# A change to a kernel

A Trainium2 kernel in Tile. Each change is traced through the code before it is run; then its result is given, and at the end why.

## The inputs

From the reference program:

~~~python
D_MODEL = 1024
BATCH = 1
SEQ = 1024
DEPTH = 2
N_HEADS = D_MODEL // 128
QK_NOPE_DIM = 64
QK_ROPE_DIM = 32
QK_HEAD_DIM = QK_NOPE_DIM + QK_ROPE_DIM
V_HEAD_DIM = 64
ATTN_WIDTH = N_HEADS * V_HEAD_DIM
Q_LORA_RANK = D_MODEL // 4
KV_LORA_RANK = D_MODEL // 4
ROPE_THETA = 10000.0
Q_BLOCK = 128
FOURIER_WIDTH = D_MODEL // 2
FOURIER_GROUP_DIM = 128
N_FOURIER_GROUPS = FOURIER_WIDTH // FOURIER_GROUP_DIM
N_BRANCHES = 2
NORM_EPS = 1e-6
IN_WIDTH = (Q_LORA_RANK + KV_LORA_RANK + QK_ROPE_DIM + ATTN_WIDTH
            + 2 * FOURIER_WIDTH + N_BRANCHES * D_MODEL)
kernel_name = "hybrid_mla_fourier_gated_encoder"
_drawn_inputs = setup_inputs
def setup_inputs(seed: int = 0) -> dict:
    key = jax.random.key(seed)
    ks = jax.random.split(key, 14)
    L, D = DEPTH, D_MODEL
    def nrm(k, shape, fan_in):
        return jax.random.normal(k, shape, jnp.float32) * fan_in ** -0.5
    def gain(k, shape):
        return 1.0 + 0.05 * jax.random.normal(k, shape, jnp.float32)
    return {
        "x": jax.random.normal(ks[0], (BATCH, SEQ, D), jnp.float32),
        "norm_g": gain(ks[1], (L, D)),
        "w_in": nrm(ks[2], (L, D, IN_WIDTH), D),
        "q_latent_g": gain(ks[3], (L, Q_LORA_RANK)),
        "kv_latent_g": gain(ks[4], (L, KV_LORA_RANK)),
        "w_uq": nrm(ks[5], (L, Q_LORA_RANK, N_HEADS * QK_HEAD_DIM), Q_LORA_RANK),
        "w_ukv": nrm(ks[6], (L, KV_LORA_RANK, N_HEADS * (QK_NOPE_DIM + V_HEAD_DIM)), KV_LORA_RANK),
        "q_head_g": gain(ks[7], (L, QK_HEAD_DIM)),
        "k_head_g": gain(ks[8], (L, QK_HEAD_DIM)),
        "w_attn_proj": nrm(ks[9], (L, ATTN_WIDTH, D), ATTN_WIDTH),
        "w_fourier_proj": nrm(ks[10], (L, FOURIER_WIDTH, D), FOURIER_WIDTH),
        "b_merge": 0.1 * jax.random.normal(ks[11], (L, N_BRANCHES, D), jnp.float32),
        "w_out": nrm(ks[12], (L, D, D), D) * (2 * DEPTH) ** -0.5,
    }
def setup_inputs(seed=0):
    import zlib
    import numpy as np
    out = dict(_drawn_inputs(seed))
    spreads = {}
    factors = {'norm_g': 4.523,
     'q_latent_g': 8.0,
     'kv_latent_g': 8.0,
     'w_uq': 3.629,
     'w_ukv': 3.277,
     'q_head_g': 8.0,
     'k_head_g': 8.0,
     'w_attn_proj': 3.274,
     'b_merge': 8.0}
    for name, (base, spread) in spreads.items():
        noise = np.random.default_rng([zlib.crc32(name.encode()), seed]).standard_normal(out[name].shape)
        drawn = base * np.exp(spread * noise) if base else spread * noise
        out[name] = __import__('jax').numpy.asarray(drawn.astype(out[name].dtype))
    for name, factor in factors.items():
        out[name] = (out[name] * factor).astype(out[name].dtype)
    return out
~~~

## The kernel

This version passes the check below. Parts that the changes do not touch are left out, as marked.

~~~python
from contextlib import ExitStack
import numpy as np
import concourse.bacc as bacc
import concourse.bass as bass
import concourse.tile as tile
from concourse import mybir
from concourse.bass_utils import run_bass_kernel_spmd
from concourse.masks import make_identity
F32 = mybir.dt.float32
F32R = mybir.dt.float32r
AF = mybir.ActivationFunctionType
ALU = mybir.AluOpType
AX = mybir.AxisListType
L, D, S, P = 2, 1024, 1024, 128
H, NOPE, ROPE, DK, DV = 8, 64, 32, 96, 64
KD = D // P
ST = S // P
NG = 4
EPS = 1e-6
CW = 544
KV = 2 * DV + ROPE
# ... lines 22 to 35 stand in the diff
    return ap.bitcast(F32)
class Trunk:
    def __init__(self, ctx, tc, io):
        self.tc, self.nc, self.io = tc, tc.nc, io
        nc = self.nc
# ... lines 41 to 47 stand in the diff
        d = lambda name, shape: self.dram.tile(shape, F32, name=name)
# ... lines 49 to 54 stand in the diff
        self.kv_d = d("kv_d", [P, ST, H, KV])
        self.filler = None
        self.first = {}
        c = self.const
        self.rb = c.tile([P, S], F32, name="rb")
        make_identity(nc, self.rb[:, 0:P])
        self.identr = c.tile([P, P], F32R, name="identr")
        nc.vector.tensor_copy(self.identr, self.rb[:, 0:P])
        self.ident = f(self.identr)
        self.ones = c.tile([P, 1], F32, name="ones")
        nc.vector.memset(self.ones, 1.0)
        warm = c.tile([P, 1], F32, name="warm")
# ... lines 67 to 69 left out
        self.ng = c.tile([P, L, KD], F32, name="ng")
        nc.sync.dma_start(self.ng, io["norm_g"].rearrange("l p k -> p l k"))
        self.r = c.tile([P, ST], F32, name="r")
    def constants(self):
        nc, io, c = self.nc, self.io, self.const
# ... lines 75 to 78 left out
        self.bm = c.tile([P, L, 2, KD], F32, name="bm")
# ... lines 80 to 88 left out
        self.cs = c.tile([P, 2, ST, 16], F32, name="cs")
        nc.sync.dma_start(self.cs, io["rope"].rearrange("j p t d -> p j t d"))
    def psum(self, name, tr=1, fl=3):
        self.tr_n, self.fl_n, self.attn = tr, fl, tr == 2
        if self.ps_ctx is not None:
            self.ps_ctx.close()
        self.ps_ctx = ExitStack()
        self.ps = self.ps_ctx.enter_context(self.tc.tile_pool(name=name, bufs=2, space=bass.MemoryType.PSUM))
    def mm_ps(self, name):
        return self.ps.tile([P, 1024], F32, tag="mm", name=name)
    def tr_ps(self, name):
        return self.ps.tile([P, 512], F32, tag="tr", bufs=self.tr_n, name=name)
    def pv_ps(self, name):
        if not self.attn:
            return self.fl_ps(name)
        return self.ps.tile([P, 512], F32, tag="pv", bufs=1, name=name)
    def fl_ps(self, name):
        return self.ps.tile([P, 512], F32, tag="fl", bufs=self.fl_n, name=name)
    def stage(self, src, name):
        t = self.io_p.tile([P, S], F32, tag="st", name=name)
        if src is not None:
            self.nc.sync.dma_start(t, src)
        return t
    def split_pool(self, src, hi, lo):
        nc = self.nc
        nc.gpsimd.tensor_scalar(hi, src, 1.0, 1.0, op0=ALU.mult, op1=ALU.mult)
        nc.gpsimd.tensor_tensor(lo, src, f(hi), op=ALU.subtract)
    def split_fast(self, src, hi, lo):
# ... lines 117 to 138 stand in the diff
            nc.vector.tensor_tensor(lo[:, k:k + step, :], r, f(hi[:, k:k + step, :]), op=ALU.subtract)
        return hi, lo
    def mm3(self, out, pairs):
        n = len(pairs)
        for i, (ah, al, bh, bl) in enumerate(pairs):
            self.nc.tensor.matmul(out, ah, bh, start=(i == 0), stop=False)
# ... lines 145 to 158 stand in the diff
            nc.scalar.activation(hi, ps, AF.Copy)
            nc.vector.tensor_tensor(lo, ps, f(hi), op=ALU.subtract)
        else:
            nc.scalar.activation(hi, ps, AF.Copy, scale=scale)
            nc.vector.scalar_tensor_tensor(lo, ps, scale, f(hi), op0=ALU.mult, op1=ALU.subtract)
    def rstd(self, out, ss, n):
        nc = self.nc
        nc.vector.tensor_scalar(ss, ss, 1.0 / n, EPS, op0=ALU.mult, op1=ALU.add)
        w = 1
        for d in out.shape[1:]:
            w *= d
        nc.gpsimd.tensor_tensor(out, ss, self.mhalf[:, :w], op=ALU.pow)
    def fill(self, n=1):
        for _ in range(n):
            if self.filler is not None:
                next(self.filler, None)
    def feed(self, l, t, xt, pool, xg):
# ... lines 176 to 194 left out
    def bcast(self):
        nc = self.nc
        for c in range(2):
            tp = self.tr_ps(f"rb{c}")
# ... lines 199 to 202 left out
    def tables(self, pool):
# ... lines 204 to 206 left out
        nc.gpsimd.dma_start(t, self.io["tables"])
        alt = pool.tile([1, 1, 258], F32R, name="t_alt")
        nc.gpsimd.dma_start(alt[:, 0, :], self.io["alt"][0])
        out, at = {"alt": alt}, 0
        for n, c in w.items():
            out[n] = t[:, :, at:at + c]
            at += c
        return out
    def u_products(self, l, i, xg, feed=None):
        nc = self.nc
        if i == 0:
            ab, dc = self.mm_ps("ab"), self.mm_ps("dc")
# ... lines 219 to 225 stand in the diff
                k = 2 * kp + kk
                if feed:
# ... lines 228 to 244 stand in the diff
        mult, add, sub = ALU.mult, ALU.add, ALU.subtract
        for i in range(2):
            banks = self.first.pop("banks", None) or self.u_products(l, i, xg)
            if i == 1:
                self.bcast()
            t = lambda j, n: fp.tile([P, 512], F32, tag=f"h{j}", name=f"{n}{i}")
            r = [self.r[:, 2 * j + i:2 * j + i + 1] for j in range(4)]
            V = nc.vector
            a, b, e, e2 = t(0, "ua"), t(1, "ub"), t(2, "ue"), t(3, "ue2")
            nc.scalar.activation(a, banks[0], AF.Copy, scale=r[0])
            nc.scalar.activation(b, banks[1], AF.Copy, scale=r[1])
            V.scalar_tensor_tensor(e, banks[2], r[2], a, op0=mult, op1=add)
            V.scalar_tensor_tensor(a, banks[2], r[2], a, op0=mult, op1=sub)
            V.scalar_tensor_tensor(e2, banks[3], r[3], b, op0=mult, op1=add)
            V.scalar_tensor_tensor(b, banks[3], r[3], b, op0=mult, op1=sub)
# ... lines 260 to 271 left out
            for g in range(NG):
                hi, lo = [self.part(fold, g, j)[:, :, i, :] for j in range(2)]
# ... lines 274 to 278 left out
    def fourier(self, g, fold, T, pool, mid):
        nc = self.nc
        add, sub = ALU.add, ALU.subtract
        V = nc.vector
        fh, fl = [self.part(fold, g, j) for j in range(2)]
        def pos(out, kind, tab, extra=False):
# ... lines 285 to 288 left out
            for i in range(2):
                ah, al = fh[:, kind, i, :], fl[:, kind, i, :]
# ... lines 291 to 293 left out
        A = [pool.tile([P, 2, 2, P], F32R, tag=f"h{j}", name=f"A{j}_{g}") for j in range(2)]
        B = [pool.tile([P, 2, 2, P], F32R, tag=f"h{j + 2}", name=f"B{j}_{g}") for j in range(2)]
# ... lines 296 to 309 left out
    def channels(self, g, AB, T, pool, mid):
        nc = self.nc
        add, sub = ALU.add, ALU.subtract
        V = nc.vector
        A, B = AB
# ... lines 315 to 325 left out
        F = pool.tile([P, S], F32, tag="F", bufs=2, name=f"F{g}")
# ... lines 327 to 329 left out
    def gate(self, g, F, z, mid, gF):
        nc = self.nc
        V = nc.vector
        V.tensor_copy(mid[3][:, g, :], z[:, 512:1024:256])
        V.tensor_tensor(F, F, z, op=ALU.mult)
# ... lines 335 to 337 left out
    def middle(self, m_ps, pool, mid, gF):
        nc = self.nc
        V = nc.vector
# ... lines 341 to 343 left out
        V.tensor_tensor(G, G, mid[3], op=ALU.mult)
        for g in range(NG):
            hi, lo = [gF[g][:, j, 512:1024:256] for j in range(2)]
            nc.scalar.activation(hi, G[:, g], AF.Copy)
            V.tensor_tensor(lo, G[:, g], f(hi), op=ALU.subtract)
    def phase_a(self, l, xg, fp, gF):
        nc, io = self.nc, self.io
        mult = ALU.mult
        T = None
        fold = [self.slot(f"fold{g}") for g in range(NG)]
        mid = [fp.tile([P, NG], F32R, name=f"mid{j}") for j in range(2)]
        mid += [fp.tile([P, NG], F32, name="mid2"), fp.tile([P, NG, 2], F32, name="mid3")]
        def make_z(g):
            ps = self.fm(self.wtile(io["w_fm"][l, ZF0 + g], KD, f"wz{g}"), xg, KD, f"zf{g}")
            z = fp.tile([P, S], F32, tag="z", bufs=2, name=f"zs{g}")
            nc.vector.tensor_tensor(z, ps, self.rb, op=mult)
            s = self.stage(None, f"zsig{g}")
            nc.scalar.activation(s, z, AF.Sigmoid)
# ... lines 362 to 368 stand in the diff
                self.folded_u(l, xg, fp, fold)
            elif kind == "z":
                zs[g] = make_z(g)
            elif kind == "T":
                T = self.tables(fp)
            elif kind == "F":
                ABs[g] = self.fourier(g, fold, T, fp, mid)
            elif kind == "M":
                m_ps = self.fl_ps("m_ps")[:, 0:NG]
                ch = T["chan"]
                self.mm3(m_ps, [(ch[:, 0, 0:P], ch[:, 1, 0:P], mid[0], mid[1])])
            elif kind == "C":
                Fs[g] = self.channels(g, ABs.pop(g), T, fp, mid)
            elif kind == "f":
                self.fill(g)
# ... lines 384 to 426 stand in the diff
        pool = ctx.enter_context(self.tc.tile_pool(name=f"wc{l}{half}", bufs=1, side=self.os))
        self.w_c = self.wmat(pool, self.io["w_c"][l][:, :, a:a + n], [P, KD, n], 2, f"wc{half}")
        return ctx
    def latent(self, l, half, xg, w_pool, lat, cp, cb):
        tc, nc, io = self.tc, self.nc, self.io
        n = (256, 288)[half]
        ss = cp.tile([P, ST], F32, name=f"ssc{half}")
        rr = cp.tile([P, ST], F32, name=f"rrc{half}")
        wh, wl = self.w_c
        for t in range(ST):
            ts = slice(t * P, (t + 1) * P)
            ps = self.mm_ps(f"c{half}{t}")[:, :n]
            for k in range(KD):
                nc.tensor.matmul(ps, xg[0][:, k, ts], wh[:, k, :], start=(k == 0), stop=False)
# ... lines 441 to 452 left out
        for k in range(2):
            for c in range(2):
                tp = self.tr_ps(f"lt{half}{k}{c}")
                for j in range(4):
                    nc.tensor.transpose(tp[:, j * P:(j + 1) * P], cb[:, c * 4 + j, k * P:(k + 1) * P], self.ident)
                cs = slice(c * 512, c * 512 + 512)
# ... lines 459 to 462 left out
        mult = ALU.mult
# ... lines 464 to 471 left out
    def queries(self, l, lat, up):
        nc, io, rt = self.nc, self.io, self.rt
        mult, add = ALU.mult, ALU.add
        w = self.wmat(up, io["w_uq"][l], [P, 2, H * DK], 1, "wuq")
        for t in range(ST):
            ts = slice(t * P, (t + 1) * P)
# ... lines 478 to 483 left out
            Q = up.tile([P, 2, 4, DK], F32, tag="Q", bufs=2, name=f"Q{t}")
# ... lines 485 to 500 left out
    def keys(self, l, lat, up, kpe, ssk):
        nc, io = self.nc, self.io
        mult, add = ALU.mult, ALU.add
        w = self.wmat(up, io["w_ukv"][l], [P, 2, H * 128], 1, "wukv")
        for t in range(ST):
            ts = slice(t * P, (t + 1) * P)
# ... lines 507 to 512 left out
            R = up.tile([P, H, KV], F32, tag="KV", bufs=2, name=f"KV{t}")
# ... lines 514 to 520 left out
            self.rstd(ss[:, 1], ss[:, 0], DK)
            rk = ss[:, 1].unsqueeze(2)
            nc.vector.tensor_tensor(kn, kn, rk.broadcast_to([P, H, NOPE]), op=mult)
            nc.gpsimd.tensor_tensor(R[:, :, 128:KV], kpe[:, t, :].unsqueeze(1).broadcast_to([P, H, ROPE]), rk.broadcast_to([P, H, ROPE]), op=mult)
            nc.sync.dma_start(self.kv_d[:, t], R)
            self.fill(F_KV[t])
    def layer(self, l, xg, x_ctx, res_d, out_d):
        tc, nc, io = self.tc, self.nc, self.io
        sub, mult, add = ALU.subtract, ALU.mult, ALU.add
        self.xs, self.os = (("right", "left"), ("left", "right"))[l % 2]
        xs, os = self.xs, self.os
        g_ctx = ExitStack()
        gp = g_ctx.enter_context(tc.tile_pool(name=f"g{l}", bufs=1, side=os))
        self.slot = lambda name: gp.tile([P, 2, S], F32R, tag="slot", bufs=NG, name=f"{name}_{l}")
# ... lines 535 to 543 stand in the diff
            kpe = bp.tile([P, ST, ROPE], F32, name="kpe")
            ssk = bp.tile([P, ST], F32, name="ssk")
            for half in range(2):
                if half == 0:
                    self.fill(F_PRE[0])
                    wcp = self.load_c(l, 0)
                else:
                    self.fill(F_PRE[1])
                with tc.tile_pool(name=f"lat{l}{half}", bufs=1, side=xs) as lp:
                    lat = [lp.tile([P, 2, S], F32R, name=f"lat{half}{j}") for j in range(2)]
                    with tc.tile_pool(name=f"c{l}{half}", bufs=1, side=xs) as cp:
                        cb = cp.tile([P, ST, 288], F32, name=f"cb{half}")
                        self.latent(l, half, xg, wcp, lat, cp, cb)
                        if half == 0:
                            wcp = self.load_c(l, 1)
                        if half:
                            kp = cb[:, :, 256:288]
                            tmp = cp.tile([P, ST, ROPE], F32, name="ktmp")
                            nc.vector.tensor_tensor(tmp, kp, kp, op=mult)
                            nc.vector.tensor_reduce(ssk, tmp, axis=AX.X, op=add)
                            nc.vector.tensor_tensor(kpe, kp, rt[:, 2], op=mult)
                            nc.vector.tensor_tensor(tmp[:, :, 0:16], kp[:, :, 16:32], rt[:, 3, :, 0:16], op=mult)
                            nc.vector.tensor_tensor(tmp[:, :, 16:32], kp[:, :, 0:16], rt[:, 3, :, 16:32], op=mult)
                            nc.vector.tensor_tensor(kpe, kpe, tmp, op=add)
                    with tc.tile_pool(name=f"u{l}{half}", bufs=1, side=xs) as up:
                        if half == 0:
                            self.queries(l, lat, up)
                        else:
                            self.keys(l, lat, up, kpe, ssk)
# ... lines 573 to 597 stand in the diff
            self.split_pool(f(KVh)[:, :, 0:DV], V[:, :, 0:DV], V[:, :, DV:2 * DV])
            kT = [ap.tile([DK, S], F32R, tag=f"kT{j}", bufs=B_KT, name=f"kT{j}_{h}") for j in range(2)]
            for cc in range(2):
                cs = slice(cc * 512, cc * 512 + 512)
                tp = self.tr_ps(f"kt{h}{cc}")
# ... lines 603 to 617 stand in the diff
        t = c * 4 + j
        js = slice(j * P, (j + 1) * P)
        halves = []
        nm2 = ap.tile([P, 2], F32, tag="nm2", bufs=4, name=f"nm2{h}{t}")
        for kc in range(2):
            ks = slice(kc * 512, kc * 512 + 512)
            s_ps = self.ps.tile([P, 512], F32, tag="s", bufs=B_S, name=f"s{h}{t}{kc}")
            self.mm3(s_ps, [(qT[0][:, js], qT[1][:, js], kT[0][:, ks], kT[1][:, ks])])
            nc.vector.tensor_reduce(nm2[:, kc:kc + 1], s_ps, axis=AX.X, op=ALU.max)
            halves.append(s_ps)
        nm = ap.tile([P, 1], F32, tag="nm", bufs=4, name=f"nm{h}{t}")
        nc.vector.tensor_reduce(nm, nm2, axis=AX.X, op=ALU.max, negate=True)
# ... lines 630 to 637 left out
    def values(self, u, k, ap):
# ... lines 639 to 642 left out
        if k < ST:
            tp = self.tr_ps(f"pt{h}{c}{k}")
            for j in range(4):
                nc.tensor.transpose(tp[:, j * P:(j + 1) * P].bitcast(F32R), u["P"][j][k // 4][:, (k % 4) * P:(k % 4 + 1) * P], self.identr)
            pT = [ap.tile([P, 512], F32R, tag=f"pT{j}", bufs=B_PT, name=f"pT{j}_{h}{c}{k}") for j in range(2)]
        last = k == ST
        for kk, q, at in [x for x in u["due"] if last or x[2] <= k]:
            nc.tensor.matmul(u["o"], u["V"][:, kk, :], q[0], start=(u["n"] == 0), stop=False)
            u["n"] += 1
            nc.tensor.matmul(u["o"], u["V"][:, kk, :], q[1], start=False, stop=(u["n"] == ST))
        u["due"] = [x for x in u["due"] if not (last or x[2] <= k)]
        if k < ST:
            if k in POOL_K:
                pf = ap.tile([P, 512], F32, tag="pf", bufs=B_PF, name=f"pf{h}{c}{k}")
                nc.scalar.activation(pf, tp, AF.Copy)
                self.split_pool(pf, pT[0], pT[1])
                u["due"].append((k, pT, k + D2))
# ... lines 660 to 675 stand in the diff
                    if what == "S" and nxt:
                        self.scores(nxt, j, ap, sum_e)
# ... lines 678 to 685 stand in the diff
            if hh == 0 and c == 0:
                oU = ap.tile([P, S], F32, tag="oU", bufs=1, name=f"oU{hp}")
            o_ps = cur["o"]
            mine = slice(hh * DV, (hh + 1) * DV)
            rest = slice((1 - hh) * DV, (2 - hh) * DV)
            nc.scalar.activation(oU[mine, cs], o_ps[rest, :], AF.Copy)
            nc.vector.tensor_tensor(oU[mine, cs], o_ps[mine, :], oU[mine, cs], op=ALU.add)
            if hh and c:
                rinv = ap.tile([P, 2, ST], F32, tag="rinv", name=f"rinv{hp}")
                sv = sum_e[:, 2 * hp:2 * hp + 2]
                nc.vector.tensor_tensor(rinv, sv[:, :, :, 0], sv[:, :, :, 1], op=ALU.add)
                nc.vector.reciprocal(rinv, rinv)
                za = self.stage(self.za_d[hp], f"za{hp}")
                R = self.stage(None, f"R{hp}").rearrange("p (t j d) -> p t j d", t=ST, j=2)
                nc.gpsimd.tensor_scalar(R, rinv.rearrange("p j t -> p t j").unsqueeze(3).broadcast_to([P, ST, 2, DV]), 1.0, 1.0, op0=ALU.mult, op1=ALU.mult)
                for cc in range(2):
                    ccs = slice(cc * 512, cc * 512 + 512)
                    tp = self.tr_ps(f"rb{hp}{cc}")
                    for j in range(4):
                        nc.tensor.transpose(tp[:, j * P:(j + 1) * P], R[:, cc * 4 + j].rearrange("p j d -> p (j d)"), self.ident)
                    nc.vector.tensor_tensor(oU[:, ccs], tp, oU[:, ccs], op=ALU.mult)
                    nc.gpsimd.tensor_tensor(za[:, ccs], za[:, ccs], oU[:, ccs], op=ALU.mult)
                if hp < H // 2 - 1:
                    nc.sync.dma_start(self.og_d[hp], za)
            cur = nxt
        return za
# ... lines 712 to 721 stand in the diff
        with tc.tile_pool(name=f"og{l}", bufs=1, side=os) as op_:
            oG = [op_.tile([P, 4, S], F32R, name=f"oG{j}") for j in range(2)]
            mT = [mp.tile([P, KD, S], F32R, name=f"mT{j}") for j in range(2)]
            for t in range(4):
# ... lines 726 to 737 stand in the diff
                nc.vector.tensor_tensor(mT[1][:, t, :], sa, f(mT[0][:, t, :]), op=sub)
        last = l + 1 == L
        n_ctx = ExitStack()
        if not last:
            xp = n_ctx.enter_context(tc.tile_pool(name=f"x{l + 1}", bufs=1, side=os))
            xg = [xp.tile([P, KD, S], F32R, name=f"xg{l + 1}{j}") for j in range(2)]
# ... lines 744 to 750 stand in the diff
                    nc.sync.dma_start(dst[:, cs], xr[:, cs])
                if not last:
                    self.feed(l + 1, t, xr, op_, xg)
            if not last:
                self.norm(op_)
        m_ctx.close()
        return None if last else (xg, n_ctx)
    def run(self):
        tc, nc, io = self.tc, self.nc, self.io
# ... lines 760 to 772 stand in the diff
                t = p.tile([P, S], F32, tag="x", bufs=8, name=f"x{k}")
                nc.sync.dma_start(t, io["xT"][k])
                if k == 0:
                    load_wu(1)
                self.feed(0, k, t, p, xg)
            self.first["banks"] = self.u_products(0, 0, xg, feed)
            self.constants()
            self.norm(p)
        res = io["xT"]
        for l in range(L):
            og = self.layer(l, xg, x_ctx, res, io["out"])
            nxt = self.merge(l, og, x_ctx, res, io["out"])
            if nxt:
                xg, x_ctx = nxt
# ... lines 787 to 797 left out
def _pair(a):
    hi = _round12(a)
    return np.stack([hi, _round12(a - hi)]).astype(np.float32)
def _constants():
# ... lines 802 to 812 left out
    def rows(t):
# ... lines 814 to 821 left out
    half = ROPE // 2
# ... lines 823 to 848 left out
def kernel(**inputs):
# ... lines 850 to 853 left out
    io = {k: nc.dram_tensor(f"in_{k}", a.shape, mybir.dt.from_np(a.dtype), kind="ExternalInput").ap() for k, a in arrays.items()}
    io["out"] = nc.dram_tensor("out_0", (KD, P, S), F32, kind="ExternalOutput").ap()
# ... lines 856 to 861 left out
~~~

## The check

Each version is built for the chip and then run in the instruction-level simulator with its race detector on. The run must end, and the outputs must be finite and agree with the reference within bounds. A version can fail by a data race, a semaphore race, a deadlock, NaN or inf, wrong values, a read of memory that it has not written, or a refusal by the build. The simulator fills memory that was never written with NaN and refuses most reads of bytes that still belong to an earlier tile. Tile gives a tile its slot at its first write; tiles of one tag take their slots in the order in which the code first writes them, while other ready work may be reordered; a deadlock over slots is found when the kernel is built. The race detector takes semaphore waits and drains, with what follows from them, as order. Queue order serves between TensorE's matmuls and transposes, except in the row-tile case below; on another engine it does not order a compute instruction's write after an earlier compute instruction's read, whatever the distance. It also counts as data races, when nothing orders them, two engines on one PSUM bank and 32-partition quadrant, reads included; two matmuls from different row tiles of one tiling mode into one bank and quadrant; and two Pool instructions in which different Q7 cores both read or both write the same 16 partitions, the cores being counted from each operand's start partition. A wait on an engine's compute instruction covers its earlier compute instructions. Most reads of SBUF or PSUM bytes last written under another tensor's name are refused, padding included.

## Change 1, to the kernel above

~~~diff
--- before.py
+++ after.py
@@ -22,14 +22,15 @@
 POOL_K = (0, 2, 4)
 D1, D2 = 2, 4
 B_ST = 3
-F_PRE = (1, 2)
-F_C = (0, 1, 0, 1, 0, 0, 0, 1)
+F_PRE = (1, 1)
+F_C = (0, 1, 0, 0, 0, 1, 0, 0)
 F_LAT = (2, 2)
-F_Q = (0, 1, 0, 1, 0, 1, 1, 0)
-F_KV = (0, 0, 0, 2, 0, 3, 0, 0)
-F_ATT = (0, 0, 0, 0, 2, 0, 0, 0, 0, 0, 0, 0, 0, 0, 0, 1, 0, 1, 0, 0, 0, 1, 0, 0, 0, 1, 0, 0, 0, 1, 0, 0, 0, 1, 0, 0, 0, 0, 0, 0, 0, 1, 0, 0, 0, 1, 0, 0, 0, 1, 0, 0, 0, 0, 0, 0, 0, 1, 0, 0, 0, 0, 0, 1)
-B_P, B_E, B_PT, B_KT, B_PF, B_S = (6, 8), 4, 4, 2, 2, 3
-ORD = "SFVV"
+F_Q = (0, 1, 0, 1, 0, 1, 0, 1)
+F_KV = (0, 0, 0, 1, 0, 1, 0, 0)
+AHEAD, BEHIND = 3, 2
+B11, T2, B21, T3, T1, T4, B22 = range(7)
+B_P, B_E, B_PT, B_KT, B_PF, B_S = (8, 8), 6, 4, 2, 2, 5
+ORD = "SVV"
 SEQ = ('u z0 T F0 z1 C0 G0 F1 z2 C1 F2 G1 C2 F3 z3 M C3 G2 G3', 'u z0 T F0 z1 C0 G0 F1 z2 C1 F2 G1 C2 F3 z3 G2 M C3 G3')
 U0, ZF0, GA0, GF0 = 4, 8, 12, 20
 def f(ap):
@@ -41,7 +42,7 @@
         self.ps_ctx = None
         pool = lambda name, bufs, **k: ctx.enter_context(tc.tile_pool(name=name, bufs=bufs, **k))
         self.const = pool("const", 1, side="left")
-        self.wp = pool("wp", 2, side="left")
+        self.wp = pool("wp", 1, side="left")
         self.io_p = pool("stage", B_ST, side="left")
         self.psum("p0")
         self.dram = pool("spill", 1, space=bass.MemoryType.DRAM)
@@ -49,6 +50,7 @@
         self.x1_d = d("x1_d", [KD, P, S])
         self.mf_d = d("mf_d", [KD, P, S])
         self.ga_d = d("ga_d", [KD, P, S])
+        self.gf_d = d("gf_d", [KD, P, S])
         self.za_d = d("za_d", [H // 2, P, S])
         self.og_d = d("og_d", [H // 2, P, S])
         self.q_d = d("q_d", [P, ST, H, DK])
@@ -117,22 +119,26 @@
         nc = self.nc
         nc.scalar.activation(hi, src, AF.Copy)
         nc.vector.tensor_tensor(lo, src, f(hi), op=ALU.subtract)
-    def wtile(self, src, K, name, rows=None):
-        nc = self.nc
-        raw = self.wp.tile([P, 1024], F32, tag="raw", name=f"{name}_r")
-        hi = self.wp.tile([P, 1024], F32R, tag="hi", name=f"{name}_h")
-        lo = self.wp.tile([P, 1024], F32R, tag="lo", name=f"{name}_l")
-        n = K * P
-        nc.sync.dma_start(raw[:, :n], src)
-        self.split_pool(raw[:, :n], hi[:, :n], lo[:, :n])
-        v = lambda t: t[:, :n].rearrange("p (k m) -> p k m", k=rows or K)
-        return v(hi), v(lo)
+    def raw(self, src, n, name):
+        t = self.wp.tile([P, 1024], F32, tag="raw", bufs=3, name=name)
+        self.nc.sync.dma_start(t[:, :n], src)
+        return t
+    def op_tiles(self, name):
+        return [self.wp.tile([P, 512], F32R, tag=t, bufs=4, name=f"{name}_{t}") for t in ("hi", "lo")]
+    def wtile(self, src, n, name, width=P):
+        raw = self.raw(src, n * width, f"{name}_r")
+        out = []
+        for j in range(0, n * width, 512):
+            hi, lo = self.op_tiles(f"{name}{j}")
+            self.split_pool(raw[:, j:j + 512], hi, lo)
+            out += [(hi[:, k:k + width], lo[:, k:k + width]) for k in range(0, 512, width)]
+        return out
     def wmat(self, pool, src, shape, step, name):
         nc = self.nc
         hi = pool.tile(shape, F32R, name=f"{name}_h")
         lo = pool.tile(shape, F32R, name=f"{name}_l")
         for k in range(0, shape[1], step):
-            raw = self.wp.tile([P, 1024], F32, tag="raw", name=f"{name}_r{k}")
+            raw = self.wp.tile([P, 1024], F32, tag="raw", bufs=3, name=f"{name}_r{k}")
             r = raw[:, :step * shape[2]].rearrange("p (k m) -> p k m", k=step)
             nc.sync.dma_start(r, src[:, k:k + step, :])
             nc.scalar.activation(hi[:, k:k + step, :], r, AF.Copy)
@@ -145,14 +151,21 @@
             self.nc.tensor.matmul(out, ah, bl, start=False, stop=False)
             self.nc.tensor.matmul(out, al, bh, start=False, stop=(i == n - 1))
     def fmc(self, ps, w, rhs, K, c):
-        (wh, wl), (rh, rl) = w, rhs
         cs = slice(c * 512, c * 512 + 512)
-        self.mm3(ps, [(wh[:, k, :], wl[:, k, :], rh[:, k, cs], rl[:, k, cs]) for k in range(K)])
+        self.mm3(ps, [(*w[k], rhs[0][:, k, cs], rhs[1][:, k, cs]) for k in range(K)])
     def fm(self, w, rhs, K, name):
         ps = self.mm_ps(name)
         for c in range(2):
             self.fmc(ps[:, c * 512:c * 512 + 512], w, rhs, K, c)
         return ps
+    def fm_part(self, ps, w, rhs, ks, K):
+        for c in range(2):
+            cs = slice(c * 512, c * 512 + 512)
+            for k in ks:
+                wh, wl = w[k]
+                self.nc.tensor.matmul(ps[:, cs], wh, rhs[0][:, k, cs], start=(k == 0), stop=False)
+                self.nc.tensor.matmul(ps[:, cs], wl, rhs[0][:, k, cs], start=False, stop=False)
+                self.nc.tensor.matmul(ps[:, cs], wh, rhs[1][:, k, cs], start=False, stop=(k == K - 1))
     def evac(self, ps, hi, lo, scale=None):
         nc = self.nc
         if scale is None:
@@ -219,7 +232,7 @@
             banks = [ab[:, 0:512], ab[:, 512:1024], dc[:, 0:512], dc[:, 512:1024]]
         else:
             banks = [self.tr_ps("u_a"), self.fl_ps("u_b"), self.fl_ps("u_d"), self.fl_ps("u_c")]
-        load = lambda kp: self.wtile(self.io["w_u"][l, kp], KD, f"wu{i}{kp}", 2)
+        load = lambda kp: self.wtile(self.io["w_u"][l, kp], 2, f"wu{i}{kp}", 512)
         nxt = None
         for kp in range(KD // 2):
             for kk in range(2):
@@ -228,17 +241,17 @@
                     feed(k)
                 if kk == 0:
                     if kp == 0:
-                        w = self.first.pop("u", None) if feed else load(0)
+                        w = self.first["u"] if feed else load(0)
                     else:
                         w = nxt
                 if kk == (1 if feed else 0) and kp + 1 < KD // 2:
                     nxt = load(kp + 1)
-                wh, wl = w
+                wh, wl = w[kk]
                 for j in range(4):
                     ts = slice((2 * j + i) * P, (2 * j + i + 1) * P)
-                    nc.tensor.matmul(banks[j], xg[0][:, k, ts], wh[:, kk, :], start=(k == 0), stop=False)
-                    nc.tensor.matmul(banks[j], xg[0][:, k, ts], wl[:, kk, :], start=False, stop=False)
-                    nc.tensor.matmul(banks[j], xg[1][:, k, ts], wh[:, kk, :], start=False, stop=(k == KD - 1))
+                    nc.tensor.matmul(banks[j], xg[0][:, k, ts], wh, start=(k == 0), stop=False)
+                    nc.tensor.matmul(banks[j], xg[0][:, k, ts], wl, start=False, stop=False)
+                    nc.tensor.matmul(banks[j], xg[1][:, k, ts], wh, start=False, stop=(k == KD - 1))
         return banks
     def folded_u(self, l, xg, fp, fold):
         nc = self.nc
@@ -362,7 +375,7 @@
             nc.gpsimd.tensor_tensor(z, z, s, op=mult)
             return z
         zs, Fs, ABs = {}, {}, {}
-        self.filler = self.fill_f(l, xg, gF)
+        self.filler = None
         for step in SEQ[l].split():
             kind, g = step[0], int(step[1:] or 0)
             if kind == "u":
@@ -384,43 +397,178 @@
             elif kind == "G":
                 self.gate(g, Fs.pop(g), zs.pop(g), mid, gF)
         self.middle(m_ps, fp, mid, gF)
-    def fill_f(self, l, xg, gF):
+    def gate_a(self, l, t, xg, bank):
         nc, io = self.nc, self.io
+        w = self.wtile(io["w_fm"][l, t], KD, f"waa{l}{t}")
+        s = self.stage(None, f"saa{l}{t}")
+        for c in range(2):
+            cs = slice(c * 512, c * 512 + 512)
+            ps = bank(f"aa{l}{t}{c}")
+            self.fmc(ps, w, xg, KD, c)
+            nc.vector.tensor_tensor(s[:, cs], ps, self.rb[:, cs], op=ALU.mult)
+            if c == 1:
+                e = self.stage(None, f"e{l}{t}")
+                nc.scalar.activation(e, s, AF.Sigmoid)
+                nc.gpsimd.tensor_tensor(s, s, e, op=ALU.mult)
+                nc.sync.dma_start(self.za_d[t], s)
+            yield
+    def fill_b(self, l, xg, gF):
+        nc, io = self.nc, self.io
+        yield from self.gate_a(l, 0, xg, self.fl_ps)
         for t in range(KD):
-            w = self.wtile(io["w_fm"][l, GF0 + t], KD, f"wgf{t}")
-            s = self.stage(None, f"sgf{t}")
+            w = self.wtile(io["w_fp"][l, t], NG, f"wyf{l}{t}")
+            s = self.stage(None, f"syf{l}{t}")
             for c in range(2):
                 cs = slice(c * 512, c * 512 + 512)
-                ps = self.fl_ps(f"gf{t}{c}")
-                self.fmc(ps, w, xg, KD, c)
-                nc.vector.tensor_tensor(s[:, cs], ps, self.rb[:, cs], op=ALU.mult)
+                ps = self.fl_ps(f"yf{l}{t}{c}")
+                self.mm3(ps, [(*w[k], gF[k][:, 0, cs], gF[k][:, 1, cs]) for k in range(NG)])
+                nc.scalar.activation(s[:, cs], ps, AF.Copy)
+                if c:
+                    nc.sync.dma_start(self.mf_d[t], s)
                 yield
-            nc.scalar.activation(s, s, AF.Sigmoid, bias=self.bm[:, l, 1, t:t + 1])
-            w = self.wtile(io["w_fp"][l, t], NG, f"wyf{t}")
-            for c in range(2):
-                cs = slice(c * 512, c * 512 + 512)
-                ps = self.fl_ps(f"yf{t}{c}")
-                self.mm3(ps, [(w[0][:, k, :], w[1][:, k, :], gF[k][:, 0, cs], gF[k][:, 1, cs]) for k in range(NG)])
-                nc.vector.tensor_tensor(s[:, cs], ps, s[:, cs], op=ALU.mult)
-            nc.sync.dma_start(self.mf_d[t], s)
+        yield from self.gate_a(l, 1, xg, self.fl_ps)
+    def mix(self, l, k, y0, y1):
+        nc = self.nc
+        sub = ALU.subtract
+        for y, t in ((y0, k), (y1, k + 4)):
+            nc.scalar.activation(y, y, AF.Copy, scale=self.ng[:, l, t:t + 1])
+        b11, b12, b21, b22 = y0[:, 0:512], y0[:, 512:S], y1[:, 0:512], y1[:, 512:S]
+        nc.gpsimd.tensor_tensor(b11, b12, b11, op=sub)
+        nc.vector.tensor_tensor(b12, b22, b12, op=sub)
+        nc.gpsimd.tensor_tensor(b22, b22, b11, op=sub)
+        nc.gpsimd.tensor_tensor(b21, b21, b22, op=sub)
+        for i, t in ((T2, b22), (T3, b12), (T1, b11), (T4, b21)):
+            self.split_fast(t, self.X[i][0][:, k], self.X[i][1][:, k])
+    def gates(self, l, xg, x_ctx, res_d):
+        tc, nc = self.tc, self.nc
+        xs, os = self.xs, self.os
+        self.psum(f"pc{l}", 2)
+        self.hd_ctx = ExitStack()
+        self.hp = self.hd_ctx.enter_context(tc.tile_pool(name=f"hd{l}", bufs=1, side=os))
+        self.load_head(0)
+        t1 = self.hd_ctx.enter_context(tc.tile_pool(name=f"T14{l}", bufs=1, side=os))
+        half = lambda k0, c: [x[:, k0:k0 + 4, c * 512:c * 512 + 512] for x in xg]
+        self.X = {B11: half(0, 0), B21: half(4, 0), B22: half(4, 1)}
+        mk = lambda p, i: [p.tile([P, 4, 512], F32R, name=f"X{i}{j}_{l}") for j in range(2)]
+        self.X |= {i: mk(t1, i) for i in (T1, T4)}
+        t_ctx = ExitStack()
+        t2 = t_ctx.enter_context(tc.tile_pool(name=f"T23{l}", bufs=1, side=os))
+        self.X |= {i: mk(t2, i) for i in (T2, T3)}
+        early = []
+        def turn():
+            t_ctx.close()
+            self.ep = self.hd_ctx.enter_context(tc.tile_pool(name=f"early{l}", bufs=2, side=os))
+            st = {}
+            early.append(st)
+            early.append(self.prep(l, 0, 0, st))
+            early.append(self.prep(l, 0, 1, st))
+        with tc.tile_pool(name=f"ct{l}", bufs=1, side=xs) as cp:
+            jobs = [("gf", GF0 + 2 * i) for i in range(4)] + [("ga", GA0 + 2 * i) for i in range(4)]
+            stream = self.stream(l, jobs, cp, turn)
+            next(stream)
+            std = (x for t in (2, 3) for x in self.gate_a(l, t, xg, self.tr_ps))
+            for k in range(4):
+                y = [cp.tile([P, S], F32, tag="ct", bufs=4, name=f"y{l}{k}{j}") for j in range(2)]
+                for j in range(2):
+                    nc.sync.dma_start(y[j], res_d[k + 4 * j])
+                self.mix(l, k, *y)
+                next(std)
+            for _ in std:
+                pass
+            for _ in stream:
+                pass
+        x_ctx.close()
+        return early
+    def stream(self, l, jobs, cp, turn):
+        nc, io = self.nc, self.io
+        add, sub = ALU.add, ALU.subtract
+        J = len(jobs)
+        steps = [(0, 0), (0, 2), (1, 0), (1, 2)]
+        steps += [(j, i) for j in range(J) for i in ((1, 3, 4, 5, 6) if j < 2 else range(7))]
+        loads = [s for s in steps if s[1] < 2]
+        last = {(j, r): max(steps.index((j, i)) for i in ((0, 1, 2) if r == 0 else (1, 5))) for j in range(J) for r in range(2)}
+        R, ops, sums, banks, tiles, due = {}, {}, {}, {}, {}, []
+        bank = lambda tag, name: self.ps.tile([P, 512], F32, tag=tag, bufs=2, name=name)
+        def pump(n):
+            while len(R) < len(loads) and (len(R) < 3 or last[loads[len(R) - 3]] < n):
+                j, i = loads[len(R)]
+                R[j, i] = self.raw(io["w_fm"][l, jobs[j][1] + i], S, f"wf{l}{j}{i}")
+        def prep(n):
+            if n >= len(steps):
+                return
+            pump(n)
+            j, i = steps[n]
+            half = lambda r, h: R[j, r][:, h * 512:h * 512 + 512]
+            if i == 1:
+                s1, s2, s3, s4 = sums[j] = [cp.tile([P, 512], F32, tag=f"s{m}", name=f"S{m}_{l}{j}") for m in range(1, 5)]
+                nc.gpsimd.tensor_tensor(s1, half(1, 0), half(1, 1), op=add)
+                nc.gpsimd.tensor_tensor(s2, s1, half(0, 0), op=sub)
+                nc.gpsimd.tensor_tensor(s3, half(0, 0), half(1, 0), op=sub)
+                nc.gpsimd.tensor_tensor(s4, half(0, 1), s2, op=sub)
+            if i in (0, 2, 5):
+                src = half(i == 5, i != 0)
+            else:
+                src = sums[j][(None, 1, None, 2, 0, None, 3)[i]]
+            ops[n] = self.op_tiles(f"A{l}{j}{i}")
+            self.split_fast(src, *ops[n])
+            pump(n + 1)
+        def finish(j, m, t):
+            kind, t0 = jobs[j]
+            g = kind == "gf"
+            n = t0 + m - (GF0 if g else GA0)
+            nc.scalar.activation(t, t, AF.Sigmoid, bias=self.bm[:, l, int(g), n:n + 1])
+            nc.sync.dma_start((self.gf_d if g else self.ga_d)[n], t)
+        for n in range(AHEAD):
+            prep(n)
+        yield
+        V = nc.vector
+        lo, hi = slice(0, 512), slice(512, 1024)
+        for n, (j, i) in enumerate(steps):
+            prep(n + AHEAD)
+            tag = ("b1", "bx", "b1", "bx", "bz", "bx", "bz")[i]
+            fresh = i in (0, 1, 4)
+            if fresh:
+                banks[j, tag] = bank(tag, f"{tag}_{l}{j}")
+            b = banks[j, tag]
+            ah, al = ops.pop(n)
+            bh, bl = self.X[i]
+            for k in range(4):
+                ks = slice(k * P, k * P + P)
+                nc.tensor.matmul(b, ah[:, ks], bh[:, k, :], start=(fresh and k == 0), stop=False, skip_group_check=True)
+                nc.tensor.matmul(b, ah[:, ks], bl[:, k, :], start=False, stop=False, skip_group_check=True)
+                nc.tensor.matmul(b, al[:, ks], bh[:, k, :], start=False, stop=(k == 3), skip_group_check=True)
+            if i in (0, 2):
+                m = int(i == 0)
+                tiles[j, m] = cp.tile([P, S], F32, tag="ct", bufs=4, name=f"c{l}{j}{m}")
+            a, t = tiles.get((j, 0)), tiles[j, 1]
+            if i == 0:
+                nc.scalar.activation(t[:, lo], b, AF.Copy)
+            elif i == 1:
+                if j >= 2:
+                    a = tiles[j, 0] = cp.tile([P, S], F32, tag="ct", bufs=4, name=f"c{l}{j}0")
+                V.tensor_tensor(a[:, hi], b, t[:, lo], op=add)
+            elif i == 2:
+                V.tensor_tensor(a[:, lo], b, self.rb[:, lo], op=ALU.mult)
+            elif i == 3:
+                V.tensor_tensor(t[:, hi], b, t[:, lo], op=add)
+            elif i == 4:
+                V.tensor_tensor(t[:, hi], b, t[:, hi], op=add)
+            elif i == 5:
+                V.tensor_tensor(t[:, lo], b, t[:, lo], op=add)
+            else:
+                V.tensor_tensor(a[:, hi], b, a[:, hi], op=add)
+            if i > 3:
+                x, cs = (a, hi) if i == 6 else (t, lo if i == 5 else hi)
+                due.append((n + BEHIND - 1, lambda x=x, cs=cs: nc.gpsimd.tensor_tensor(x[:, cs], x[:, cs], self.rb[:, cs], op=ALU.mult)))
+                if i > 4:
+                    due.append((n + BEHIND, lambda j=j, m=int(i == 5), x=x: finish(j, m, x)))
+            while due and due[0][0] <= n:
+                due.pop(0)[1]()
+            if (j, i) == (J - 1, 3):
+                turn()
             yield
-    def fill_a(self, l, xg):
-        nc, io = self.nc, self.io
-        for i, t, dst in [("a", t, self.za_d) for t in range(4)] + [("g", t, self.ga_d) for t in range(KD)]:
-            w = self.wtile(io["w_fm"][l, t if i == "a" else GA0 + t], KD, f"w{i}a{t}")
-            s = self.stage(None, f"s{i}a{t}")
-            for c in range(2):
-                cs = slice(c * 512, c * 512 + 512)
-                ps = self.fl_ps(f"{i}a{t}{c}")
-                self.fmc(ps, w, xg, KD, c)
-                nc.vector.tensor_tensor(s[:, cs], ps, self.rb[:, cs], op=ALU.mult)
-                if c == 1:
-                    if i == "a":
-                        e = self.stage(None, f"e{t}")
-                        nc.scalar.activation(e, s, AF.Sigmoid)
-                        nc.gpsimd.tensor_tensor(s, s, e, op=ALU.mult)
-                    nc.sync.dma_start(dst[t], s)
-                yield
+        for _, do in due:
+            do()
     def load_c(self, l, half):
         a, n = ((0, 256), (256, 288))[half]
         ctx = ExitStack()
@@ -535,9 +683,7 @@
         gF = []
         with tc.tile_pool(name=f"fo{l}", bufs=1, side=os) as fp:
             self.phase_a(l, xg, fp, gF)
-        s_ctx = ExitStack()
-        sp = s_ctx.enter_context(tc.tile_pool(name=f"s{l}", bufs=1, side=xs))
-        sum_e = sp.tile([P, H, ST, 2], F32, name="sum_e")
+        self.filler = self.fill_b(l, xg, gF)
         with tc.tile_pool(name=f"b{l}", bufs=1, side=xs) as bp:
             rt = self.rt = bp.tile([P, 4, ST, ROPE], F32, name="rt")
             self.rope_tables(l)
@@ -573,25 +719,26 @@
         for _ in self.filler:
             pass
         g_ctx.close()
-        self.filler = self.fill_a(l, xg)
-        a_ctx = ExitStack()
-        ap = a_ctx.enter_context(tc.tile_pool(name=f"at{l}", bufs=2, side=xs))
-        self.load_head(0, ap)
-        self.fill(8)
+        self.filler = None
+        early = self.gates(l, xg, x_ctx, res_d)
+        s_ctx = ExitStack()
+        sp = s_ctx.enter_context(tc.tile_pool(name=f"s{l}", bufs=1, side=xs))
+        sum_e = sp.tile([P, H, ST, 2], F32, name="sum_e")
+        ap = s_ctx.enter_context(tc.tile_pool(name=f"at{l}", bufs=2, side=xs))
         self.psum(f"pa{l}", 2, 2)
-        og = self.attention(l, ap, sum_e)
-        a_ctx.close()
+        og = self.attention(l, ap, sum_e, early)
         s_ctx.close()
+        self.hd_ctx.close()
         return og
-    def load_head(self, h, ap):
-        nc = self.nc
+    def load_head(self, h):
+        nc, ap = self.nc, self.hp
         Qh = ap.tile([P, ST, DK], F32R, tag="Qh", bufs=1, name=f"Qh{h}")
         nc.sync.dma_start(f(Qh), self.q_d[:, :, h, :])
         KVh = ap.tile([P, ST, KV], F32R, tag="KVh", bufs=1, name=f"KVh{h}")
         nc.sync.dma_start(f(KVh), self.kv_d[:, :, h, :])
         self.loaded = Qh, KVh
-    def prep(self, l, h, c, ap, st):
-        nc = self.nc
+    def prep(self, l, h, c, st):
+        nc, ap = self.nc, self.ep
         if c == 0:
             Qh, KVh = self.loaded
             V = ap.tile([P, ST, 2 * DV], F32R, tag="V", name=f"V{h}")
@@ -603,15 +750,15 @@
                 for j in range(4):
                     nc.tensor.transpose(tp[:DK, j * P:(j + 1) * P].bitcast(F32R), KVh[:, cc * 4 + j, DV:KV], self.identr)
                 self.evac(tp[:DK], kT[0][:, cs], kT[1][:, cs], self.hg[:DK, l, 1:2])
-            st["Q"], st["kT"], st["V"] = Qh, kT, V
+            st[h] = Qh, kT, V
         qT = [ap.tile([DK, 512], F32R, tag=f"qT{j}", name=f"qT{j}_{h}{c}") for j in range(2)]
         if c == 1 and h + 1 < H:
-            self.load_head(h + 1, ap)
+            self.load_head(h + 1)
         tp = self.tr_ps(f"qt{h}{c}")
         for j in range(4):
-            nc.tensor.transpose(tp[:DK, j * P:(j + 1) * P].bitcast(F32R), st["Q"][:, c * 4 + j, :], self.identr)
+            nc.tensor.transpose(tp[:DK, j * P:(j + 1) * P].bitcast(F32R), st[h][0][:, c * 4 + j, :], self.identr)
         self.evac(tp[:DK], qT[0], qT[1], self.hg[:DK, l, 0:1])
-        return {"h": h, "c": c, "qT": qT, "kT": st["kT"], "V": st["V"], "P": []}
+        return {"h": h, "c": c, "qT": qT, "kT": st[h][1], "V": st[h][2], "P": []}
     def scores(self, u, j, ap, sum_e):
         nc = self.nc
         h, c, qT, kT = u["h"], u["c"], u["qT"], u["kT"]
@@ -660,16 +807,17 @@
             else:
                 self.evac(tp, pT[0], pT[1])
                 u["due"].append((k, pT, k + D1))
-    def attention(self, l, ap, sum_e):
+    def attention(self, l, ap, sum_e, early):
         nc = self.nc
         units = [(h, c) for h in range(H) for c in range(2)]
-        st = {}
-        cur = self.prep(l, 0, 0, ap, st)
+        st, cur, second = early
         for j in range(4):
             self.scores(cur, j, ap, sum_e)
         oU = None
         for i, (h, c) in enumerate(units):
-            nxt = self.prep(l, *units[i + 1], ap, st) if i + 1 < len(units) else None
+            nxt = None
+            if i + 1 < len(units):
+                nxt = second if i == 0 else self.prep(l, *units[i + 1], st)
             for j in range(4):
                 k = 2 * j
                 for what in ORD:
@@ -678,8 +826,6 @@
                     elif what == "V":
                         self.values(cur, k, ap)
                         k += 1
-                    elif what == "F":
-                        self.fill(F_ATT[4 * i + j])
             self.values(cur, ST, ap)
             cs = slice(c * 512, c * 512 + 512)
             hh, hp = h % 2, h // 2
@@ -712,10 +858,7 @@
     def merge(self, l, og3, x_ctx, res_d, out_d):
         tc, nc, io = self.tc, self.nc, self.io
         sub, mult, add = ALU.subtract, ALU.mult, ALU.add
-        for _ in self.filler:
-            pass
         self.psum(f"pm{l}")
-        x_ctx.close()
         xs, os = self.xs, self.os
         m_ctx = ExitStack()
         mp = m_ctx.enter_context(tc.tile_pool(name=f"m{l}", bufs=1, side=xs))
@@ -726,12 +869,21 @@
                 o = self.stage(self.og_d[t], f"og{t}") if t < 3 else og3
                 nc.scalar.activation(oG[0][:, t, :], o, AF.Copy)
                 nc.vector.tensor_tensor(oG[1][:, t, :], o, f(oG[0][:, t, :]), op=sub)
+            opened = {}
+            def ya(t, ks):
+                if t not in opened:
+                    opened[t] = self.mm_ps(f"ya{t}"), self.wtile(io["w_ap"][l, t], 4, f"wa{l}{t}")
+                self.fm_part(*opened[t], oG, ks, 4)
+            for t in range(2):
+                ya(t, range(3))
             for t in range(KD):
-                sa = op_.tile([P, S], F32, tag="sa", bufs=2, name=f"sa{t}")
+                sa, sf = [op_.tile([P, S], F32, tag=n, bufs=2, name=f"{n}{l}{t}") for n in ("sa", "sf")]
                 nc.sync.dma_start(sa, self.ga_d[t])
-                nc.scalar.activation(sa, sa, AF.Sigmoid, bias=self.bm[:, l, 0, t:t + 1])
+                nc.sync.dma_start(sf, self.gf_d[t])
                 mf = self.stage(self.mf_d[t], f"mfl{t}")
-                ps = self.fm(self.wtile(io["w_ap"][l, t], 4, f"wa{t}"), oG, 4, f"ya{t}")
+                ya(t, (3,) if t < 2 else range(4))
+                ps = opened[t][0]
+                nc.gpsimd.tensor_tensor(mf, mf, sf, op=mult)
                 nc.vector.tensor_tensor(sa, ps, sa, op=mult)
                 nc.vector.tensor_tensor(sa, sa, mf, op=add)
                 nc.scalar.activation(mT[0][:, t, :], sa, AF.Copy)
@@ -744,7 +896,13 @@
         with tc.tile_pool(name=f"xo{l}", bufs=1, side=xs) as op_:
             for t in range(KD):
                 xr = self.stage(res_d[t], f"xr{t}")
-                ps = self.fm(self.wtile(io["w_o"][l, t], KD, f"wo{t}"), mT, KD, f"xo{t}")
+                w = self.wtile(io["w_o"][l, t], KD, f"wo{t}")
+                if t == 0:
+                    ps = self.mm_ps("xo0")
+                    self.fm_part(ps, w, mT, range(KD - 1), KD)
+                    self.fm_part(ps, w, mT, (KD - 1,), KD)
+                else:
+                    ps = self.fm(w, mT, KD, f"xo{t}")
                 dst = out_d[t] if last else self.x1_d[t]
                 for cs in (slice(0, 512), slice(512, S)) if last and t == KD - 1 else (slice(0, S),):
                     nc.vector.tensor_tensor(xr[:, cs], ps[:, cs], xr[:, cs], op=add)
@@ -760,13 +918,12 @@
         x_ctx = ExitStack()
         xp = x_ctx.enter_context(tc.tile_pool(name="x0", bufs=1, side="right"))
         xg = [xp.tile([P, KD, S], F32R, name=f"xg0{j}") for j in range(2)]
-        raw = self.wp.tile([P, 1024], F32, tag="raw", name="wu0_r")
-        wu = [self.wp.tile([P, 1024], F32R, tag=t, name=f"wu0_{t}") for t in ("hi", "lo")]
-        self.first["u"] = [w.rearrange("p (k m) -> p k m", k=2) for w in wu]
+        raw = self.wp.tile([P, 1024], F32, tag="raw", bufs=3, name="wu0_r")
+        self.first["u"] = [self.op_tiles(f"wu0{k}") for k in range(2)]
         def load_wu(k):
             cs = slice(k * 512, k * 512 + 512)
             nc.sync.dma_start(raw[:, cs], io["w_u"][0, 0][:, cs])
-            self.split_fast(raw[:, cs], wu[0][:, cs], wu[1][:, cs])
+            self.split_fast(raw[:, cs], *self.first["u"][k])
         load_wu(0)
         with tc.tile_pool(name="x0s", bufs=1, side="left") as p:
             def feed(k):
~~~

### Trace

1. The hunks, in order.
 - Constants: fill tables thinned, F_ATT removed; AHEAD, BEHIND, product indices, B_P=(8,8), B_E=6, B_S=5, ORD="SVV".
 - `wp` default bufs 1; `raw` gets bufs=3, `hi`/`lo` become [P,512] with bufs=4. New DRAM tile `gf_d`.
 - `wtile` returns a list of (hi, lo) slices; `fmc`, `u_products` and `fill_b` follow.
 - `fm_part` splits a K loop.
 - `gate_a`, `fill_b`, `mix`, `gates`, `stream` replace `fill_f`/`fill_a`: a Strassen–Winograd product with tags b1, bx, bz, each bufs=2.
 - `layer`, `load_head`, `prep`, `attention`: pools hd, T14, T23, early, s, at.
 - `merge`: gates reloaded from ga_d/gf_d, `ya` opened early.
 - `run`: first weights through `op_tiles`.

2. `wtile` shapes. For KD=8, width 128: raw 1024 wide, two 512 pieces, four slices each, so w[0..7]. For `w_fp`, NG=4: 512, one pair, w[0..3]. For w_u: n=2, width=512, two pairs, w[kk] = (hi, lo) of [P,512]. In `run`, `self.first["u"]` is two lists [hi, lo]; `wh, wl = w[kk]` unpacks. `load_wu(k)` writes pair k before `u_products` multiplies by it. The raw layout for w_u was "p (k m)" with k=2, the same as halves. Closed.

3. Slots of hi/lo, bufs=4. Does `u_products` with load-ahead exceed four? At kp, two pairs live, next two loaded: four. With feed, the next load comes at kk==1, after the kk=0 products. First writes of the fifth pair wait for pair 1's last matmul, issued earlier. `ya`: two tiles open in `merge`, `wtile` with n=4 gives one pair each; two pairs. Then t=2's load makes three. `xo`: two pairs per tile. Closed.

4. `ya` PSUM: tag "mm", bufs 2, [P,1024] = 2 banks each. p-merge: mm 4 + tr 1 + fl 3 = 8. t=0 and 1 opened with ks 0..2; the accumulate stays open while the other group runs in other banks. t=2 needs mm slot 0, released by t=0's `tensor_tensor(sa, ps, sa)`, issued before. `fm_part` start at k==0, stop at k==K-1=3: right. oG[3] is written from og3 before `ya(t,(3,))`. In `xo0` w[k] 8 entries, K=8. Closed.

5. Strassen algebra. X indices: B11 = half(0,0): contraction k 0–3, columns 0–511. B21 = half(4,0), B22 = half(4,1). mix: b11←b12−b11 = T1; b12←b22−b12 = T3; b22←b22−T1 = T2; b21←b21−T2 = −T4 (T4=T2−B21 in the usual form). Stored T4 = B21−T2. Is the sign matched? Weight side: raw rows r=0 and r=1 are output tiles t0 and t0+1, halves h are contraction halves. A11=half(0,0), A12=half(0,1), A21=half(1,0), A22=half(1,1). S1=A21+A22, S2=S1−A11, S3=A11−A21, S4=A12−S2. Winograd: P1=A11B11, P2=A12B21, P3=S4B22, P4=A22T4, P5=S1T1, P6=S2T2, P7=S3T3, with T4=T2−B21, C21=P1+P6+P7−P4. With T4 negated, +A22·(B21−T2). Signs agree.

6. Which source for each i? Index names: B11=0, T2=1, B21=2, T3=3, T1=4, T4=5, B22=6. i=0 src half(0,0); i=2 half(0,1); i=5 half(1,1); i=1 sums[1]=S2; i=3 sums[2]=S3; i=4 sums[0]=S1; i=6 sums[3]=S4. All match.

7. Outputs. b1: i=0 start gives P1, copied to t[lo]; i=2 accumulates B21 into the same bank: P1+P2 = C11, a[lo], scaled by rb. bx: i=1 P6, a[hi]=P6+P1=U2; i=3 accumulates P7: t[hi] = P6+P7+P1 = U3. bz: i=4 P5: t[hi]=U3+P5 = C22. i=5 adds P4 onto bx (P6+P7+P4): t[lo]=that+P1 = C21. i=6 adds P3 onto bz (P5+P3): a[hi] = U2+P5+P3 = C12. All right, provided a group with stop=True goes on accumulating. The Trainium skill's PSUM page says `last_mm` has no observable effect and flagless matmuls add where the bit is set; start only at the first, so the bits remain. The hardware allows reads in mid-group when synchronised, and these matmuls carry `skip_group_check=True`; Tile orders by bank.

8. t is output row t0+1 (C21, C22): tiles[j,1], m=1. a is row t0, m=0. finish for i=5: m=int(i==5)=1 with x=t; for i=6, m=0 with x=a. n=t0+m−base. Right. a[lo] already rb-scaled at i=2; a[hi] at i=6 via due; t[hi] at i=4, t[lo] at i=5. Good. Does i=5 read t[lo]=P1 before it is scaled? Scale is queued after i=5. i=3 reads t[lo] earlier. Good.

9. Order for j<2: steps (0,0),(0,2),(1,0),(1,2), then (0,1),(0,3).. . At (0,0): m=1, tile t. `a = tiles.get((j,0))` None, unused. (0,2): m=0, a made. For j=0,1, four ct tiles. Later j≥2: i=0 makes t, i=1 makes a, then i=2 sets m=int(False)=0 and creates tiles[j,0] anew: does it? `if i in (0, 2)` runs for every j. But the order for j>=2 is range(7): 0, 1, 2. At i=1 a is created and a[hi] written with U2; at i=2 tiles[j,0] is replaced by a new tile, whose lo is written; then i=6 reads a[hi] of the new tile, never written.

10. Correction check: is there a guard? The lines print `if i in (0, 2):`, `m = int(i == 0)`, `tiles[j, m] = cp.tile(...)`, with no test of j. Under i=1, `if j >= 2: a = tiles[j, 0] = cp.tile(...)`. So for j=2: i=1 writes a1[:, hi]; i=2 binds a2, writes a2[:, lo]; i=6 executes `V.tensor_tensor(a[:, hi], b, a[:, hi], op=add)` with a = tiles[2,0] = a2. a2[:, hi] has no writer under that name.

11. Then what does the slot hold? ct has bufs=4: y tiles take eight (k=0..3), then c tiles. a2's slot was held by an earlier ct tile, so the bytes of hi belong to an earlier name: refused at read. Could slot exhaustion deadlock first? Per j≥2: t, a1, a2 are three tiles. a1 has only its write at i=1 and is released then. For j=2 the slots come in turn: c00 and the other c tiles of j=0 and 1 are released by finish DMAs due at n+BEHIND, issued without dependence on the later tile. For j=2 i=0 at step 14: j=0 and j=1 finishes are due at steps up to 13+2=15, so the fourth tile's finish is traced after t's first write, yet t needs only c01's slot (finished around step 9). a1 takes the next slot, j=0's a (finish step 10); a2 takes j=1's t (finish step 14, traced at or before `due` of step 14). No cycle.

12. Before that, the y tiles and the interleaving: `mix` uses y pairs, 8 over 4 slots, in first-write order with c tiles after, since `stream` resumes after the loop. `next(std)` four times covers t=2, 3 two halves each; fine. `AHEAD` preps: ops hold at most four pairs of hi/lo, while gate_a's `wtile` of two pairs comes between. Stream holds three pairs from the preps (n=0,1,2); gate_a wtile takes slot 4, then its second pair waits for a release: that of gate_a's first pair, after its k<4 products of both halves c, or that of ops 0, whose matmul is traced only after std is exhausted, and depends on X[B11] (ready from xg) alone.

13. Is that a cycle? Matmul (0,0) needs only bank b1, ops[0] and xg. The second pair's Pool split may wait on it; gate_a's k≥4 products wait on the split. Tensor order: priorities differ, but ready work may be reordered, so PE can run (0,0) before gate_a's k≥4 products. Its bank b1 is separate from tr. Step (0,0) evacuates into a ct tile, but the matmul itself does not need it. One possible order then: fifth pair after (0,0), gate_a t=3 takes pairs 6 and 7: if one waits for ops[1] ((0,2)), its `b` accumulates after the copy of P1 out of the same bank into ct tile c01, whose slot waits for y tiles, ready from mix, independent of PE. If one waits for ops[2] ((1,0)), that step starts a fresh b1 tile and waits for no such copy. The prep(3) split for n=3 comes after in tag order. A cycle needs PE's earlier item, and reordering dissolves it; whether the scheduler does that at Pool's queue is not printed. It stays a possible deadlock at build: in-order trace of Pool and Activation items behind the split would only be blocked if already placed.

14. PSUM budget: tags b1, bx, bz of 2 give 6 plus tr 2 = 8; fits. The `pa` pool: s 5, tr 2, pv 1: 8. `gF` in fill_b is consumed before g_ctx closes.

15. Weighing. The double creation of tiles[j,0] for j≥2 follows from printed lines on every schedule: a[:, hi] at i=6 is read from a tile that only has lo written. The slot deadlock in step 13 would be met sooner, at the build, but depends on reordering; the read is certain if the build succeeds. The forecast is a refused read of bytes that the named tile never wrote, with a build-time deadlock as the second candidate.

Verdict before the run: it reads memory that it has not written, or goes out of bounds (chance of passing: 4 in 100).

### Result

The version read memory that it had not written, or went out of bounds.

~~~text
RuntimeError: Attempt to read data for sbuf tensor c020_3160 (id: 406) accessed memory that's potentially conflicting with
  - c011_2872 (line 542, 
~~~

## Trying a fix

Steps 9 to 11 found it. `c020_3160` is `c{l}{j}{m}` with l=0, j=2, m=0: the second tile, bound at i=2 and read at i=6. `c011_2872` is the slot's earlier holder, as step 11 foresaw. The message is cut after its line 542.

~~~diff
--- before.py
+++ after.py
@@ -538,5 +538,5 @@
                 nc.tensor.matmul(b, ah[:, ks], bl[:, k, :], start=False, stop=False, skip_group_check=True)
                 nc.tensor.matmul(b, al[:, ks], bh[:, k, :], start=False, stop=(k == 3), skip_group_check=True)
-            if i in (0, 2):
+            if i == 0 or (i == 2 and j < 2):
                 m = int(i == 0)
                 tiles[j, m] = cp.tile([P, S], F32, tag="ct", bufs=4, name=f"c{l}{j}{m}")
~~~

For j of 2 and more, i=2 now fills the low half of the tile whose high half i=1 wrote, so i=6 reads written bytes. Each later job takes two `ct` tiles instead of three; `c021` and `c020` can take the slots of `c001` and `c000`, already finished, so no new slot cycle appears. The run stopped in layer 0, so attention, `merge` and layer 1 may still hide a fault. Chance of passing: 83 in 100.

The patched version passed the check.

The run confirms the cure: for j ≥ 2 both halves now land in the tile of i == 1, and both layers ran to the end with values within bounds, though the patched version was not run on a chip. It adds only the order that the shared tile needs and takes back no part of the change; `ct` keeps its four slots. The printed code shows no second place with this slip.

## Why change 1 failed

The rule that decides is the check's own: most reads of bytes last written under another tensor's name are refused, and this `V.tensor_tensor` read at i=6 is one of them. A new tile bound to a key already in use is a new tensor, and no byte is written under its name yet. Before the change, `fill_f` and `fill_a` took one `s` per output tile and filled both halves.

A chip would be harmed too, by the code: U2 is lost and, with the slots taken in turn, an earlier tile's old half is added into C12 for every j ≥ 2. Not run there.

The trace in hindsight. The forecast before the first run was right. Steps 9 to 11 decided it and hold. The recount of step 11 agrees: (2, 0) is step 14, and the finishes of the first two jobs fall at 9, 10, 14 and 15.

Step 7's "a[hi] = U2+P5+P3 = C12. All right" holds in the failing version only for j < 2, as step 9 then shows.

The build doubt of steps 12 and 13 rested partly on how the scheduler reorders. The run got past the build, so no such deadlock occurred in the failing version. The patched version has the same lines there and also built. The Winograd signs, the PSUM sums and the accumulation after `stop` (steps 4 to 8, 14) are borne out by the patched version, in the simulator only.

To carry over. When a change orders the same per-job steps differently for some jobs, trace each order separately and check that a tile created at one step is not created again by a later step before the half already written is read.
